# A change to a kernel

A Trainium2 kernel in raw Bass. Each change is traced through the code before it is run; then its result is given, and at the end why.

## The inputs

From the reference program:

~~~python
D_MODEL = 1024
BATCH = 1
SEQ = 256
DEPTH = 2
DEC_BATCH = 1
DEC_SEQ = 512
PAST_LEN = 128
N_MIXERS = 2
D_FF = 2816
FFN_RESIDUAL_WEIGHT = 0.5
CONV_WIDTH = 31
CONV_HALF = CONV_WIDTH // 2
N_HEADS = 8
QK_NOPE_DIM = 128
QK_ROPE_DIM = 64
V_HEAD_DIM = 128
Q_LORA_RANK = 384
KV_LORA_RANK = 256
ROPE_THETA = 10000.0
Q_BLOCK = 128
NORM_EPS = 1e-6
kernel_name = 'hybrid_conformer_mla_encoder'
_drawn_inputs = setup_inputs
def setup_inputs(seed: int = 0) -> dict:
    key = jax.random.key(seed)
    ks = iter(jax.random.split(key, 64))
    def w(shape, fan_in):
        return jax.random.normal(next(ks), shape, jnp.float32) * fan_in ** -0.5
    def g(n):
        return 1.0 + 0.01 * jax.random.normal(next(ks), (n,), jnp.float32)
    def b(n):
        return 0.01 * jax.random.normal(next(ks), (n,), jnp.float32)
    p = {}
    p['x_prompt'] = jax.random.normal(next(ks), (BATCH, SEQ, D_MODEL), jnp.float32)
    p['x_sample'] = jax.random.normal(next(ks), (DEC_BATCH, DEC_SEQ, D_MODEL), jnp.float32)
    def add_ffn(prefix):
        p[prefix + '_pre_g'] = g(D_MODEL)
        p[prefix + '_w_gate'] = w((D_MODEL, D_FF), D_MODEL)
        p[prefix + '_w_up'] = w((D_MODEL, D_FF), D_MODEL)
        p[prefix + '_w_down'] = w((D_FF, D_MODEL), D_FF)
        p[prefix + '_post_g'] = g(D_MODEL)
    add_ffn('l0_ffn1')
    p['l0_mix_pre_g'] = g(D_MODEL)
    p['l0_conv_w_pw1'] = w((D_MODEL, 2 * D_MODEL), D_MODEL)
    p['l0_conv_b_pw1'] = b(2 * D_MODEL)
    p['l0_conv_w_dw'] = w((CONV_WIDTH, D_MODEL), CONV_WIDTH)
    p['l0_conv_b_dw'] = b(D_MODEL)
    p['l0_conv_ln_g'] = g(D_MODEL)
    p['l0_conv_ln_b'] = b(D_MODEL)
    p['l0_conv_w_pw2'] = w((D_MODEL, D_MODEL), D_MODEL)
    p['l0_conv_b_pw2'] = b(D_MODEL)
    p['l0_mix_post_g'] = g(D_MODEL)
    add_ffn('l0_ffn2')
    add_ffn('l1_ffn1')
    p['l1_mix_pre_g'] = g(D_MODEL)
    p['l1_mla_w_dq'] = w((D_MODEL, Q_LORA_RANK), D_MODEL)
    p['l1_mla_q_norm_g'] = g(Q_LORA_RANK)
    p['l1_mla_w_uq'] = w((Q_LORA_RANK, N_HEADS * (QK_NOPE_DIM + QK_ROPE_DIM)), Q_LORA_RANK)
    p['l1_mla_w_dkv'] = w((D_MODEL, KV_LORA_RANK + QK_ROPE_DIM), D_MODEL)
    p['l1_mla_kv_norm_g'] = g(KV_LORA_RANK)
    p['l1_mla_w_uk'] = w((KV_LORA_RANK, N_HEADS * QK_NOPE_DIM), KV_LORA_RANK)
    p['l1_mla_w_uv'] = w((KV_LORA_RANK, N_HEADS * V_HEAD_DIM), KV_LORA_RANK)
    p['l1_mla_w_o'] = w((N_HEADS * V_HEAD_DIM, D_MODEL), N_HEADS * V_HEAD_DIM)
    p['l1_mix_post_g'] = g(D_MODEL)
    add_ffn('l1_ffn2')
    return p
def setup_inputs(seed=0):
    import zlib
    import numpy as np
    out = dict(_drawn_inputs(seed))
    spreads = {}
    factors = {'l0_ffn1_pre_g': 7.749,
     'l0_ffn1_post_g': 8.0,
     'l0_mix_pre_g': 7.321,
     'l0_conv_b_pw1': 4.33,
     'l0_conv_ln_g': 5.233,
     'l0_conv_ln_b': 4.063,
     'l0_mix_post_g': 7.168,
     'l0_ffn2_pre_g': 8.0,
     'l0_ffn2_post_g': 8.0,
     'l1_ffn1_pre_g': 8.0,
     'l1_ffn1_post_g': 8.0,
     'l1_mix_pre_g': 8.0,
     'l1_mla_q_norm_g': 8.0,
     'l1_mla_kv_norm_g': 8.0,
     'l1_mix_post_g': 64.0,
     'l1_ffn2_pre_g': 64.0,
     'l1_ffn2_post_g': 64.0,
     'l0_conv_b_dw': 4.219,
     'l0_conv_b_pw2': 3.575}
    for name, (base, spread) in spreads.items():
        noise = np.random.default_rng([zlib.crc32(name.encode()), seed]).standard_normal(out[name].shape)
        drawn = base * np.exp(spread * noise) if base else spread * noise
        out[name] = __import__('jax').numpy.asarray(drawn.astype(out[name].dtype))
    for name, factor in factors.items():
        out[name] = (out[name] * factor).astype(out[name].dtype)
    return out
~~~

## The kernel

This version passes the check below. Parts that the changes do not touch are left out, as marked.

~~~python
from contextlib import ExitStack
import concourse.bass as bass
from concourse import mybir
F32 = mybir.dt.float32
F32R = mybir.dt.float32r
I32 = mybir.dt.int32
ALU = mybir.AluOpType
ACT = mybir.ActivationFunctionType
AX_X = mybir.AxisListType.X
P = 128
D_MODEL = 1024
KT = D_MODEL // P
D_FF = 2816
PROMPT, SAMPLE = 256, 512
TOK = PROMPT + SAMPLE
HALF = TOK // 2
TT = HALF // P
EPS = 1e-6
CHUNKS = D_FF // P
BLOCKS = ((0, 8), (8, 8), (16, CHUNKS - 16))
RING = 4
UNIT = KT * P
TAPS = 31
PAD = TAPS // 2
SEG = PROMPT + 2 * PAD
PADDED = SEG + SAMPLE + 2 * PAD
CONV_OUT = PADDED - 2 * PAD
HEADS = 8
NOPE, ROPE, VDIM = 128, 64, 128
Q_RANK, KV_RANK = 384, 256
QT, KVT = Q_RANK // P, KV_RANK // P
PAIRS = HEADS // 2
SCALE = float(NOPE + ROPE) ** -0.5
FFN_UNITS = 2 * CHUNKS + KT * len(BLOCKS)
SUBLAYERS = []
# ... lines 36 to 42 left out
UNITS = _unit
VEC = {}
_col = 0
for _name, _n in ([(f"pre{i}", KT) for i in range(6)] + [(f"post{i}", KT) for i in range(6)]
                  + [("b_pw1", 2 * KT), ("b_dw", KT), ("ln_g", KT), ("ln_b", KT), ("b_pw2", KT),
                     ("w_dw", KT * TAPS), ("q_g", QT), ("kv_g", KVT)]):
    VEC[_name] = _col
    _col += _n
VECS = _col
CREDIT = 2
def at(start, count=1):
    return bass.ds(start, count)
def trunk(nc, x_in, weights, vectors, rope_in, ident_in, y_out, stages=len(SUBLAYERS)):
    with ExitStack() as ctx:
        place, spot = [(nc.sbuf_base + 31) // 32 * 32], {}
        def sbuf(name, shape, dt=F32):
            size = 4
            for n in shape[1:]:
                size *= n
            spot[name] = place[0]
            place[0] += (size + 31) // 32 * 32
            return nc.alloc_sbuf_tensor_at(name, shape, dt, offset=spot[name])
        def over(name, shape, offset, dt=F32):
            return nc.alloc_sbuf_tensor_at(name, shape, dt, offset=offset)
        def sem(name):
            return ctx.enter_context(nc.semaphore(name))
        x = sbuf("x", [P, KT, TOK])
        xg = sbuf("xg", [P, 2, KT, TOK], F32R)
# ... lines 71 to 76 left out
        gu = sbuf("gu", [P, 2, 2, HALF])
# ... lines 78 to 82 left out
        r_pre = sbuf("r_pre", [P, 2, HALF])
        mean_w = sbuf("mean_w", [P, P])
        ones_w = sbuf("ones_w", [P, P])
        ident = sbuf("ident", [P, P])
        diag = sbuf("diag", [P, TT, P])
        newton = sbuf("newton", [P, 4, 4 * TT])
        soft = sbuf("soft", [P, 4, 2])
        carrier = sbuf("carrier", [P, 3])
        assert place[0] <= nc.sbuf_usable_end, place[0] - nc.sbuf_usable_end
        cin = over("cin", [P, 2, PADDED], spot["h"])
        cacc = over("cacc", [P, 2, CONV_OUT], spot["h"] + 2 * PADDED * 4)
        KV0, KR = QT, QT + KVT
        v_r = over("v_r", [P, 2, TOK // P, 2 * VDIM], spot["y"], F32R)
        qn_r = over("qn_r", [P, 2, 2, TOK], spot["y"] + TOK // P * 2 * VDIM * 8, F32R)
        kn_r = over("kn_r", [P, 2, 2, TOK], spot["x"], F32R)
        KEYS = SAMPLE // P
        pt_a = [over(f"pt_a{i}", [P, KEYS, 256], spot["x"] + 2 * TOK * 8 + i * KEYS * 1024, F32R) for i in range(2)]
        pt_b = [over(f"pt_b{i}", [P, KEYS, 256], spot["h"] + (i * KT + 6) * TOK * 4, F32R) for i in range(2)]
        pt = [pt_a, pt_b]
        qr_r = over("qr_r", [P, 2, TOK], spot["sq"], F32R)
        rope_tmp = over("rope_tmp", [P, 4, HALF], spot["act_out"])
        table = over("table", [P, 2, TOK], spot["r_post"])
        probs = over("probs", [P, 2, SAMPLE], spot["gu"])
        lat_diag = over("lat_diag", [P, 4, TT, P], spot["act_out"])
        ps = ctx.enter_context(nc.psum_tensor("ps", [P, 8, 512], F32))
        OUT_BANK, SPREAD_BANK, SUM_BANK = 4, 6, 7
        x_kept = nc.dram_tensor("x_kept", (P, KT, TOK), F32, kind="Internal").ap()
        x_loaded, vec_loaded, ident_loaded = sem("x_loaded"), sem("vec_loaded"), sem("ident_loaded")
        w_loaded = [sem(f"w_loaded{s}") for s in range(RING)]
        mean_ready, consts = sem("mean_ready"), sem("consts")
        w_hi, w_split, w_used = sem("w_hi"), sem("w_split"), sem("w_used")
        up_full, scaled, act_done, prod_done = sem("up_full"), sem("scaled"), sem("act_done"), sem("prod_done")
        h_hi, h_done = sem("h_hi"), sem("h_done")
# ... lines 116 to 125 left out
        lat_sq, lat_f = sem("lat_sq"), sem("lat_f")
        proj_full, part_hi, part_done = sem("proj_full"), sem("part_hi"), sem("part_done")
        swapped, rope_part, rotated = sem("swapped"), sem("rope_part"), sem("rotated")
        s_full, s_max, s_nmax, s_exp, s_inv, p_done = (
            sem(n) for n in ("s_full", "s_max", "s_nmax", "s_exp", "s_inv", "p_done"))
        tr_full, pt_hi, pt_done = sem("tr_full"), sem("pt_hi"), sem("pt_done")
        pv_full, o_hi, o_done = sem("pv_full"), sem("o_hi"), sem("o_done")
# ... lines 133 to 135 left out
        def cols(half):
            return slice(half * HALF, (half + 1) * HALF)
        def v(name, k):
            return vec[:, at(VEC[name] + k)]
        def step(b, half, k):
            return (b * 2 + half) * KT + k
        def ffn_items(b):
            return 2 * CHUNKS * sum(kind == "ffn" for kind, *_ in SUBLAYERS[:b])
        def act_items(b):
            return ffn_items(b) + 2 * KT * (b > 1)
        def norm(b, what, half=0):
            base = 4 * b + 2 * (b > 1) + 4 * (b > 4)
            return base + half + {"pre": 0, "inner": 2, "post": 2 + 2 * (b == 1) + 4 * (b == 4)}[what]
        STARTING = ((0, 0), (1, 0), (0, 1), (1, 1))
        STEADY = ((0, 0), (0, 1), (1, 0), (1, 1))
        START_BANKS = (0, 2, OUT_BANK, 2)
        STEADY_BANKS = (0, 2, 0, 2)
        OUTS = tuple((m, half) for m in range(KT) for half in range(2))
        LAST_OUTS = OUTS[:12] + ((6, 0), (7, 0), (6, 1), (7, 1))
        def square_place(half, k):
            if half == 0 and k < 4:
                return gu[:, k // 2, k % 2, :]
            if half == 0 and k < 6:
                return act_out[:, k - 4, :]
            return sq[:, k % 2, :]
        Q_TILES = [(i // 6, (i % 6) * P, (0, PROMPT) if i % 6 < 2 else (PROMPT, SAMPLE)) for i in range(12)]
        LAT_SQ = [gu[:, 0, 0, :], gu[:, 0, 1, :], gu[:, 1, 0, :], gu[:, 1, 1, :], act_out[:, 0, :],
                  act_out[:, 1, :], prod[:, 0, :], prod[:, 1, :], sq[:, 0, :], sq[:, 1, :]]
        LATENTS = QT + KVT
        LAT_PARTS = 2 * (LATENTS + 1)
        PROJ = 13
# ... lines 167 to 175 left out
            def load(u, s):
                sp.wait_ge(w_split, u - (RING - 1))
                sp.dma_start(w_stage[:, at(s), :], weights[at(u), :, :].rearrange("a p n -> p a n")
                             ).then_inc(w_loaded[s], 16)
# ... lines 180 to 195 left out
            def split(u, s, loads):
                pool.wait_ge(w_loaded[s], 16 * loads)
                if not isinstance(u, int) or u >= RING:
                    pool.wait_ge(w_used, u - (RING - 1))
                pool.tensor_tensor(carrier[:, 0:1], carrier[:, 0:1], carrier[:, 0:1], ALU.add)
                pool.tensor_copy(w_ring[:, s, 0, :], w_stage[:, s, :]).then_inc(w_hi, 1)
                pool.wait_ge(w_hi, u + 1)
                pool.tensor_tensor(w_ring[:, s, 1, :], w_stage[:, s, :], w_ring[:, s, 0, :].bitcast(F32),
                                   ALU.subtract).then_inc(w_split, 1)
# ... lines 205 to 213 left out
        def _(pe):
            def mm3(out, w, v, start, stop, release=False):
                mm = pe.matmul(out, w[0], v[0], start=start, stop=False)
                if release:
                    mm.then_inc(w_used, 1)
                pe.matmul(out, w[1], v[0], start=False, stop=False)
                return pe.matmul(out, w[0], v[1], start=False, stop=stop)
            def tile(s, t, n=P):
                return [w_ring[:, s % RING, i, t * P:t * P + n] for i in range(2)]
            def both(t, k, c):
                return [t[:, i, k, c] for i in range(2)]
            def sums(bank, c0, squares, first, last):
                for c in range(TT):
                    mm = pe.matmul(ps[:, bank, c0 + c:c0 + c + 1], squares[:, c * P:(c + 1) * P], ones_w[:, 0:1],
                                   start=first and c == 0, stop=last, skip_group_check=True)
                return mm
            def spread(no, bank=SPREAD_BANK, d=None):
                pe.wait_ge(diag_ready, no + 1)
                pe.matmul(ps[:, bank, 0:HALF], ones_w[:, :], (diag[:, :, :] if d is None else d
                          ).rearrange("p a n -> p (a n)"), start=True, stop=True).then_inc(spread_full, 1)
            def pre_square(b, half, k):
                pe.wait_ge(pre_sq, step(b, half, k) + 1)
                if half == 1 and k == 0:
                    pe.wait_ge(sums_read, norm(b, "pre") + 1)
                mm = sums(SUM_BANK, 0, square_place(half, k), k == 0, k == KT - 1)
                mm.then_inc(pre_sq_used, 1)
            def post_square(b, half):
                pe.wait_ge(acc_done, 2 * b + half + 1)
                sums(SPREAD_BANK, 0, acc[:, half, :], True, True).then_inc(sums_full, 1)
            def up_item(q, bank, s, half, release, starting=None, n=None):
                for k in range(KT):
# ... lines 245 to 263 left out
                    if starting is not None and n == 2 and k >= 2:
                        pre_square(starting, 1, k - 2)
                mm.then_inc(up_full, 1)
                if starting is not None and n == 2:
                    pre_square(starting, 1, KT - 2)
                    pre_square(starting, 1, KT - 1)
            def up_start(b, unit, q):
                for n, (j, half) in enumerate(STARTING):
                    pe.wait_ge(w_split, unit + 2 * j + 2)
                    if n == 2:
                        pe.wait_ge(y_done, SUBLAYERS[b][3] + CREDIT)
                    elif q + n >= 2:
                        pe.wait_ge(scaled, q + n - 1)
                    up_item(q + n, START_BANKS[n], unit + 2 * j, half, n == 3 or (n == 0 and b > 0),
                            starting=b, n=n)
            def up_pair(q, unit, s):
                for n, (j, half) in enumerate(STEADY):
                    if half == 0:
                        pe.wait_ge(w_split, unit + (2 * j + 2))
                    pe.wait_ge(scaled, q + (n - 1))
                    up_item(q, STEADY_BANKS[n], s + 2 * j, half, half == 0)
            def out_items(d, unit, s, src, nk, outs, release_first=True, need=None, last_of=None):
                m0 = outs[0][0]
                for n, (m, half) in enumerate(outs):
# ... lines 288 to 292 left out
                    for k in range(nk):
# ... lines 294 to 297 left out
                        if last_of is not None and (n, k) == (15, nk // 2):
                            spread(norm(last_of, "post", 0))
                    mm.then_inc(out_full, 1)
            def attention(b, unit):
                up_q = SUBLAYERS[b][2] + 4
# ... lines 303 to 307 left out
                for g in range(4):
                    tiles = range(QT) if g < 2 else range(QT, LATENTS)
                    for t in tiles:
                        mm = sums(SUM_BANK, g * TT, LAT_SQ[2 * t + g % 2], t == tiles[0], t == tiles[-1])
                        if g == 0 and t == 0:
                            mm.then_inc(w_used, 1)
                    mm.then_inc(sums_full, 1)
                for g in range(4):
                    spread(norm(b, "inner") + g, g, lat_diag[:, g, :, :])
                with pe.Fori(0, PAIRS) as p:
                    base = unit + 2 * QT
                    s = base % RING
                    for n in range(PROJ):
                        if n == 0:
                            pe.wait_ge(part_done, p * PROJ + LAT_PARTS)
                            pe.wait_ge(o_done, p * 6)
                        elif n > 3:
                            pe.wait_ge(part_done, p * PROJ + (LAT_PARTS + n - 3))
                        bank = n % 4
                        if n in (0, 4, 6, 10):
                            pe.wait_ge(w_split, p * 4 + (base + (0, 4, 6, 10).index(n) + 1))
# ... lines 329 to 342 left out
                        else:
                            for i in range(2):
                                t = (n - 10) * 2 + i
                                for k in range(KVT):
                                    mm = mm3(ps[:, bank, i * 256:(i + 1) * 256],
                                             both(h, KV0 + k, slice(t * P, (t + 1) * P)),
                                             tile(s + 3, 2 * k, 256), k == 0, k == KVT - 1,
                                             release=rel and k == 0 and i == 0)
                        mm.then_inc(proj_full, 1)
                    def scores(i):
                        head, q0, (k0, nk) = Q_TILES[i]
                        if i == 0:
                            pe.wait_ge(part_done, p * PROJ + (LAT_PARTS + PROJ))
                        pe.wait_ge(s_exp, p * 12 + max(i - 1, 0))
                        out = ps[:, 4 + i % 2, 0:nk]
                        qs, ks = slice(q0, q0 + P), slice(k0, k0 + nk)
                        mm3(out, both(qn_r, head, qs), both(kn_r, head, ks), True, False, release=(i == 0))
                        r = slice(head * ROPE, (head + 1) * ROPE)
                        mm3(out, [qr_r[r, j, qs] for j in range(2)], [h[r, j, KR, ks] for j in range(2)],
                            False, True).then_inc(s_full, 1)
                    def transposes(i):
                        head, q0, (k0, nk) = Q_TILES[i]
                        pe.wait_ge(p_done, p * 12 + (i + 1))
                        if i % 2 == 0:
                            pe.wait_ge(pt_done, p * 6 + i // 2)
                        for t in range(nk // P):
                            c = (t % 2) * 256 + (i % 2) * P
                            mm = pe.transpose(ps[:, 6 + t // 2, c:c + P], probs[:, i % 2, t * P:(t + 1) * P],
                                              ident[:, :])
                        mm.then_inc(tr_full, 1)
                    def values(j):
                        head, q0, (k0, nk) = Q_TILES[2 * j]
                        pe.wait_ge(pt_done, p * 6 + (j + 1))
                        if j >= 4:
                            pe.wait_ge(o_done, p * 6 + (j - 3))
                        for t in range(nk // P):
                            mm = mm3(ps[:, j % 4, 0:256],
                                     [v_r[:, i, k0 // P + t, head * VDIM:(head + 1) * VDIM] for i in range(2)],
                                     [pt[j % 2][i][:, t, :] for i in range(2)], t == 0, t == nk // P - 1)
                        mm.then_inc(pv_full, 1)
                    for i in range(14):
                        if i < 12:
                            scores(i)
                        if i >= 3 and i % 2 == 1:
                            values((i - 3) // 2)
                        if 1 <= i < 13:
                            transposes(i - 1)
            pe.wait_ge(mean_ready, 3)
            pe.wait_ge(ident_loaded, 16)
            for b, (kind, unit, q, d) in enumerate(todo):
                up_start(b, unit, q)
                if kind == "ffn":
                    for n, (c0, nc_) in enumerate(BLOCKS):
# ... lines 396 to 406 left out
                elif kind == "conv":
                    with pe.Fori(1, KT // 2) as i:
                        up_pair(i * 4 + q, i * 4 + unit, unit)
                    for k in range(KT):
                        pe.wait_ge(conv_done, k + 1)
                        for half in range(2):
                            mm = pe.matmul(ps[:, SPREAD_BANK + half, 0:HALF], mean_w[:, :], y[:, k, cols(half)],
                                           start=(k == 0), stop=(k == KT - 1))
                    mm.then_inc(mean_full, 1)
                    for half in range(2):
                        for k in range(KT):
# ... lines 418 to 424 left out
                else:
                    attention(b, unit)
                    pe.wait_ge(o_done, 6 * PAIRS)
                    ub = unit + 2 * QT + 4 * PAIRS
                    out_items(d, ub, ub, xg, KT, LAST_OUTS, release_first=False, last_of=b)
# ... lines 430 to 432 left out
        def _(act):
            def input_hi(b, half, k):
                if b == 0:
                    act.wait_ge(x_loaded, 16)
                else:
                    act.wait_ge(x_done, step(b - 1, half, k) + 1)
                act.activation(xg[:, 0, k, cols(half)], x[:, k, cols(half)], ACT.Copy,
                               scale=v(f"pre{b}", k)).then_inc(xg_hi, 1)
            def input_square(b, half, k):
                if half == 1:
                    act.wait_ge(pre_sq_used, step(b, half, k) - 1)
                act.activation(square_place(half, k), x[:, k, cols(half)], ACT.Square).then_inc(pre_sq, 1)
            def output_square(d, n, m, half):
                act.wait_ge(y_done, d + (n + 1 + CREDIT))
                act.activation(sq[:, n % 2, :], y[:, m, cols(half)], ACT.Square).then_inc(sq_done, 1)
            def ffn_item(q, g, par, c, half):
                act.wait_ge(scaled, q + 1)
                act.activation(act_out[:, par, :], gu[:, par, 0, :], ACT.Silu).then_inc(act_done, 1)
                act.wait_ge(prod_done, g + 1)
                act.activation(h[:, 0, at(c), cols(half)], prod[:, par:par + 1, :], ACT.Copy).then_inc(h_hi, 1)
            def conv_item(q, par, c):
                act.wait_ge(scaled, q + 1)
                act.activation(carrier[:, 1 + par:2 + par], gu[:, par, 1, 0:1], ACT.Copy)
                act.activation(act_out[:, par, :], gu[:, par, 1, :], ACT.Sigmoid,
                               bias=v("b_pw1", c + KT)).then_inc(act_done, 1)
            def start(b, d):
                for k in range(KT - 2):
# ... lines 460 to 475 left out
            def swap(src, half):
                for g in range(4):
                    to = g ^ 1
                    ins = act.activation(rope_tmp[32 * to:32 * to + 32, 0, :], src[32 * g:32 * g + 32],
                                         ACT.Copy)
                ins.then_inc(swapped, 1)
            def attention(b, q):
# ... lines 483 to 492 left out
                for n in range(2 * LATENTS):
                    act.wait_ge(lat_f, n + 1)
                    act.activation(h[:, 0, n // 2, cols(n % 2)], prod[:, n % 2, :], ACT.Copy).then_inc(part_hi, 1)
                act.wait_ge(part_done, 2 * LATENTS)
                for half in range(2):
                    if half == 1:
                        act.wait_ge(part_done, 2 * LATENTS + 1)
                    swap(y[:, KR, cols(half)], half)
                    act.wait_ge(rotated, half + 1)
                    act.activation(h[:, 0, KR, cols(half)], rope_tmp[:, 3, :], ACT.Copy).then_inc(part_hi, 1)
                act.wait_ge(x_saved, 16)
                act.wait_ge(part_done, LAT_PARTS)
                with act.Fori(0, PAIRS) as p:
                    for n in range(PROJ):
                        act.wait_ge(proj_full, p * PROJ + (n + 1))
                        bank, half = n % 4, n % 2
                        if n < 4:
                            act.activation(qn_r[:, 0, n // 2, cols(half)], ps[:, bank, 0:HALF], ACT.Copy
                                           ).then_inc(part_hi, 1)
                        elif n < 6:
                            act.wait_ge(part_done, p * PROJ + (LAT_PARTS + n))
                            swap(ps[:, bank, 0:HALF], half)
                            act.wait_ge(rotated, p * 2 + (n - 4 + 3))
# ... lines 516 to 521 left out
                            act.activation(v_r[:, 0, t:t + 2, :],
                                           ps[:, bank, :].rearrange("p (a n) -> p a n", a=2), ACT.Copy
                                           ).then_inc(part_hi, 1)
                    def expo(i):
                        nk = Q_TILES[i][2][1]
                        act.wait_ge(s_nmax, p * 12 + (i + 1))
                        act.wait_ge(tr_full, p * 12 + max(i - 1, 0))
                        act.activation(probs[:, i % 2, 0:nk], ps[:, 4 + i % 2, 0:nk], ACT.Exp,
                                       bias=soft[:, 1, i % 2:i % 2 + 1], scale=SCALE,
                                       accum_out=soft[:, 2, i % 2:i % 2 + 1]).then_inc(s_exp, 1)
                    def turned(j):
                        nk = Q_TILES[2 * j][2][1]
                        act.wait_ge(tr_full, p * 12 + (2 * j + 2))
                        act.wait_ge(pv_full, p * 6 + max(j - 1, 0))
                        for g in range(nk // 256):
                            ins = act.activation(pt[j % 2][0][:, 2 * g:2 * g + 2, :],
                                                 ps[:, 6 + g, :].rearrange("p (a n) -> p a n", a=2), ACT.Copy)
                        ins.then_inc(pt_hi, 1)
                    def output(j):
                        head, q0, _ = Q_TILES[2 * j]
                        act.wait_ge(pv_full, p * 6 + (j + 1))
                        act.activation(xg[:, 0, at(p * 2 + head), q0:q0 + 256], ps[:, j % 4:j % 4 + 1, 0:256],
                                       ACT.Copy).then_inc(o_hi, 1)
                    for i in range(16):
                        if i < 12:
                            expo(i)
                        if i >= 2 and i % 2 == 0 and i < 14:
                            turned((i - 2) // 2)
                        if i >= 5 and i % 2 == 1:
                            output((i - 5) // 2)
                act.wait_ge(o_done, 6 * PAIRS)
                act.dma_start(x[:, :, :], x_kept).then_inc(x_back, 16)
            act.wait_ge(vec_loaded, 16)
            start(0, 0)
            for b, (kind, unit, q, d) in enumerate(todo):
                g = ffn_items(b)
# ... lines 558 to 567 left out
                elif kind == "conv":
# ... lines 569 to 579 left out
                    for n in range(2 * KT):
# ... lines 581 to 584 left out
                        act.activation(act_out[:, k % 2, :], prod[:, k % 2, :], ACT.Silu,
                                       bias=v("ln_b", k)).then_inc(ln_act, 1)
                        act.wait_ge(ln_act, n + 1)
                        act.activation(xg[:, 0, k, cols(half)], act_out[:, k % 2, :], ACT.Copy).then_inc(ln_hi, 1)
                else:
                    attention(b, q)
# ... lines 591 to 598 left out
        def _(dve):
            steps = [0]
            def stepped(ins):
                steps[0] += 1
                ins.then_inc(newton_step, 1)
                dve.wait_ge(newton_step, steps[0])
            def read_sums(src, c0, n, count):
                dve.tensor_scalar(newton[:, 0, c0:c0 + n], src, 1.0 / count, EPS, ALU.mult, ALU.add
                                  ).then_inc(sums_read, 1)
            def inverse_root(n):
                v_, r, a, b_ = (newton[:, i, 0:n] for i in range(4))
                stepped(dve.tensor_scalar(a.bitcast(I32), v_.bitcast(I32), 1, None, ALU.logical_shift_right))
                stepped(dve.tensor_scalar(r.bitcast(I32), a.bitcast(I32), -1.0, float(0x5F3759DF),
                                          ALU.mult, ALU.add))
                for _ in range(3):
                    stepped(dve.scalar_tensor_tensor(a, r, -0.5, r, ALU.mult, ALU.mult))
                    stepped(dve.tensor_tensor(b_, a, v_, ALU.mult))
                    stepped(dve.scalar_tensor_tensor(r, b_, 1.5, r, ALU.add, ALU.mult))
            def diagonals(to, c0):
                for c in range(TT):
                    ins = dve.tensor_scalar(to[:, c, :], ident[:, :], newton[:, 1, c0 + c:c0 + c + 1], None, ALU.mult)
                ins.then_inc(diag_ready, 1)
            copied = [0]
            def take_spread(no, out):
                dve.wait_ge(spread_full, no + 1)
                dve.tensor_copy(out, ps[:, SPREAD_BANK, 0:HALF]).then_inc(rms_done, 1)
                copied[0] += 1
                dve.wait_ge(rms_done, copied[0])
            def pre_read(b, half):
                dve.wait_ge(pre_sq_used, step(b, half, KT - 1) + 1)
                read_sums(ps[:, SUM_BANK, 0:TT], 0, TT, D_MODEL)
                dve.wait_ge(sums_read, norm(b, "pre", half) + 1)
            def pre_rms(b, half):
                inverse_root(TT)
                diagonals(diag, 0)
                take_spread(norm(b, "pre", half), r_pre[:, half, :])
            def post_rms(b, half):
                no = norm(b, "post", half)
                dve.wait_ge(sums_full, 2 * b + 4 * (b > 3) + half + 1)
                read_sums(ps[:, SPREAD_BANK, 0:TT], 0, TT, D_MODEL)
                dve.wait_ge(sums_read, no + 1)
                inverse_root(TT)
                diagonals(diag, 0)
                take_spread(no, r_post[:, half, :])
            def input_lo(b, half, k):
                dve.wait_ge(xg_hi, step(b, half, k) + 1)
                dve.scalar_tensor_tensor(xg[:, 1, k, cols(half)], x[:, k, cols(half)], v(f"pre{b}", k),
                                         xg[:, 0, k, cols(half)].bitcast(F32), ALU.mult, ALU.subtract
                                         ).then_inc(xg_done, 1)
# ... lines 648 to 669 left out
            def scale_item(kind, q, bank, par, j, half):
                dve.wait_ge(up_full, q + 1)
                dst = y[:, 2 * j:2 * j + 2, cols(half)] if kind == "mla" else gu[:, par, :, :]
                dve.tensor_tensor(dst, ps[:, bank:bank + 2, 0:HALF],
                                  r_pre[:, half:half + 1, :].broadcast_to([P, 2, HALF]), ALU.mult
                                  ).then_inc(scaled, 1)
            def ffn_item(a, g, par, c, half):
                dve.wait_ge(act_done, a + 1)
                dve.tensor_tensor(prod[:, par, :], act_out[:, par, :], gu[:, par, 1, :], ALU.mult
                                  ).then_inc(prod_done, 1)
                dve.wait_ge(h_hi, g + 1)
                dve.tensor_tensor(h[:, 1, at(c), cols(half)], prod[:, par:par + 1, :],
                                  h[:, 0, at(c), cols(half)].bitcast(F32), ALU.subtract).then_inc(h_done, 1)
            def take_out(d, n, m, half, first, bias=None):
                dve.wait_ge(out_full, d + (n + 1))
                dst = y[:, at(m), cols(half)]
                src = ps[:, OUT_BANK + n % 2:OUT_BANK + n % 2 + 1, 0:HALF]
                if bias is not None:
                    dve.tensor_scalar(dst, src, bias, None, ALU.add).then_inc(y_done, 1)
                elif first:
                    dve.tensor_copy(dst, src).then_inc(y_done, 1)
                else:
                    dve.tensor_tensor(dst, dst, src, ALU.add).then_inc(y_done, 1)
            def sum_square(b, n, m, half):
                dve.wait_ge(sq_done, 2 * KT * b + n + 1)
                if m == 0:
                    ins = dve.tensor_copy(acc[:, half, :], sq[:, n % 2, :])
                else:
                    ins = dve.tensor_tensor(acc[:, half, :], acc[:, half, :], sq[:, n % 2, :], ALU.add)
                if m == KT - 1:
                    ins.then_inc(acc_done, 1)
# ... lines 701 to 720 left out
            def glu(a, par, c, half, slot):
                dve.wait_ge(act_done, a + 1)
                spans = (((0, PROMPT, PAD), (PROMPT, HALF, SEG + PAD)) if half == 0
                         else ((0, HALF, SEG + PAD + HALF - PROMPT),))
                for f, t, to in spans:
                    dve.scalar_tensor_tensor(cin[:, slot, to:to + t - f], gu[:, par, 0, f:t], v("b_pw1", c),
                                             act_out[:, par, f:t], ALU.add, ALU.mult).then_inc(conv_in, 1)
# ... lines 728 to 746 left out
            def layer_norm():
# ... lines 748 to 752 left out
                def ln_lo(n):
                    half, k = n // KT, n % KT
                    dve.wait_ge(ln_hi, n + 1)
                    dve.tensor_tensor(xg[:, 1, k, cols(half)], act_out[:, k % 2, :],
                                      xg[:, 0, k, cols(half)].bitcast(F32), ALU.subtract).then_inc(ln_split, 1)
                for n in range(2 * KT):
# ... lines 759 to 769 left out
                    dve.scalar_tensor_tensor(prod[:, k % 2, :], y[:, k, cols(half)], v("ln_g", k),
                                             ps[:, SPREAD_BANK + half, 0:HALF], ALU.mult, ALU.mult).then_inc(ln_done, 1)
                    if n >= 1:
                        ln_lo(n - 1)
                ln_lo(2 * KT - 1)
            def rotate(src, half, n, put_lo):
                dve.wait_ge(swapped, n + 1)
                dve.tensor_tensor(rope_tmp[:, 1, :], src, table[:, 0, cols(half)], ALU.mult).then_inc(rope_part, 1)
                dve.tensor_tensor(rope_tmp[:, 2, :], rope_tmp[:, 0, :], table[:, 1, cols(half)], ALU.mult
                                  ).then_inc(rope_part, 1)
                dve.wait_ge(rope_part, n * 2 + 2)
                dve.tensor_tensor(rope_tmp[:, 3, :], rope_tmp[:, 1, :], rope_tmp[:, 2, :], ALU.add
                                  ).then_inc(rotated, 1)
            def attention(b, q):
# ... lines 784 to 788 left out
                for g in range(2):
                    dve.tensor_copy(newton[:, 3, g:g + 1], ident[:, 0:1]).then_inc(sums_read, 1)
                dve.wait_ge(sums_read, norm(b, "inner") + 4)
                inverse_root(4 * TT)
                for g in range(4):
                    diagonals(lat_diag[:, g, :, :], g * TT)
                dve.wait_ge(spread_full, norm(b, "inner") + 4)
                def lat_lo(n):
                    dve.wait_ge(part_hi, n + 1)
                    dve.tensor_tensor(h[:, 1, n // 2, cols(n % 2)], prod[:, n % 2, :],
                                      h[:, 0, n // 2, cols(n % 2)].bitcast(F32), ALU.subtract
                                      ).then_inc(part_done, 1)
                for n in range(2 * LATENTS):
                    t, half = n // 2, n % 2
                    gamma = v("q_g", t) if t < QT else v("kv_g", t - QT)
                    if n >= 2:
                        dve.wait_ge(part_done, n - 1)
                    dve.scalar_tensor_tensor(prod[:, half, :], y[:, t, cols(half)], gamma,
                                             ps[:, 2 * (t >= QT) + half, 0:HALF], ALU.mult, ALU.mult
                                             ).then_inc(lat_f, 1)
                    if n >= 1:
                        lat_lo(n - 1)
                lat_lo(2 * LATENTS - 1)
                dve.wait_ge(table_loaded, 16)
                for half in range(2):
                    rotate(y[:, KR, cols(half)], half, half, None)
                    dve.wait_ge(part_hi, 2 * LATENTS + half + 1)
                    dve.tensor_tensor(h[:, 1, KR, cols(half)], rope_tmp[:, 3, :],
                                      h[:, 0, KR, cols(half)].bitcast(F32), ALU.subtract).then_inc(part_done, 1)
                dve.wait_ge(x_saved, 16)
                with dve.Fori(0, PAIRS) as p:
                    for n in range(PROJ):
                        bank, half = n % 4, n % 2
                        if n in (4, 5):
                            dve.wait_ge(proj_full, p * PROJ + (n + 1))
                            rotate(ps[:, bank, 0:HALF], half, p * 2 + (n - 2), None)
                        dve.wait_ge(part_hi, p * PROJ + (LAT_PARTS + n + 1))
                        src = ps[:, bank, 0:HALF]
                        if n < 4:
# ... lines 828 to 833 left out
                        else:
                            t = (n - 10) * 2
                            hi, lo = (v_r[:, i, t:t + 2, :] for i in range(2))
                            src = ps[:, bank, :].rearrange("p (a n) -> p a n", a=2)
                        dve.tensor_tensor(lo, src, hi.bitcast(F32), ALU.subtract).then_inc(part_done, 1)
                    def row_max(i):
                        nk, s = Q_TILES[i][2][1], i % 2
                        dve.wait_ge(s_full, p * 12 + (i + 1))
                        dve.tensor_reduce(soft[:, 0, s:s + 1], ps[:, 4 + s, 0:nk], AX_X, ALU.max).then_inc(s_max, 1)
                        dve.wait_ge(s_max, p * 12 + (i + 1))
                        dve.tensor_scalar(soft[:, 1, s:s + 1], soft[:, 0, s:s + 1], -SCALE, None, ALU.mult
                                          ).then_inc(s_nmax, 1)
                    def divide(i):
                        nk, s = Q_TILES[i][2][1], i % 2
                        dve.wait_ge(s_exp, p * 12 + (i + 1))
                        dve.reciprocal(soft[:, 3, s:s + 1], soft[:, 2, s:s + 1]).then_inc(s_inv, 1)
                        dve.wait_ge(s_inv, p * 12 + (i + 1))
                        dve.tensor_scalar(probs[:, s, 0:nk], probs[:, s, 0:nk], soft[:, 3, s:s + 1], None,
                                          ALU.mult).then_inc(p_done, 1)
                    def turned(j):
                        nk = Q_TILES[2 * j][2][1]
                        dve.wait_ge(pt_hi, p * 6 + (j + 1))
                        for g in range(nk // 256):
                            ins = dve.tensor_tensor(pt[j % 2][1][:, 2 * g:2 * g + 2, :],
                                                    ps[:, 6 + g, :].rearrange("p (a n) -> p a n", a=2),
                                                    pt[j % 2][0][:, 2 * g:2 * g + 2, :].bitcast(F32),
                                                    ALU.subtract)
                        ins.then_inc(pt_done, 1)
                    def output(j):
                        head, q0, _ = Q_TILES[2 * j]
                        dve.wait_ge(o_hi, p * 6 + (j + 1))
                        dve.tensor_tensor(xg[:, 1, at(p * 2 + head), q0:q0 + 256], ps[:, j % 4:j % 4 + 1, 0:256],
                                          xg[:, 0, at(p * 2 + head), q0:q0 + 256].bitcast(F32), ALU.subtract
                                          ).then_inc(o_done, 1)
                    for i in range(17):
                        if i < 12:
                            row_max(i)
                        if 1 <= i < 13:
                            divide(i - 1)
                        if i >= 3 and i % 2 == 1 and i < 15:
                            turned((i - 3) // 2)
                        if i >= 6 and i % 2 == 0:
                            output((i - 6) // 2)
            dve.wait_ge(vec_loaded, 16)
            dve.tensor_scalar(half_post[:, :], vec[:, VEC["post0"]:VEC["post0"] + 6 * KT], 0.5, None,
                              ALU.mult).then_inc(consts, 1)
            dve.wait_ge(ident_loaded, 16)
            for i in range(CREDIT):
                dve.memset(acc[:, i, :], 0.0).then_inc(y_done, 1)
# ... lines 883 to 945 left out
WEIGHT_SETS = (("ffn", "l0_ffn1_"), ("conv", "l0_conv_"), ("ffn", "l0_ffn2_"),
               ("ffn", "l1_ffn1_"), ("mla", "l1_mla_"), ("ffn", "l1_ffn2_"))
PRE = ("l0_ffn1_pre_g", "l0_mix_pre_g", "l0_ffn2_pre_g", "l1_ffn1_pre_g", "l1_mix_pre_g", "l1_ffn2_pre_g")
POST = tuple(n.replace("_pre_", "_post_") for n in PRE)
def kernel(**inputs):
# ... lines 951 to 954 left out
    def tiles(w, m):
        return w[:, m * P:(m + 1) * P].reshape(-1, P, P).transpose(1, 0, 2)
    units = np.zeros((UNITS, P, KT, P), np.float32)
    u = 0
    def put(t):
        nonlocal u
        units[u, :, :t.shape[1]] = t
        u += 1
# ... lines 963 to 997 left out
    def column(name, t):
        t = t.reshape(-1, P).T
        vectors[:, VEC[name]:VEC[name] + t.shape[1]] = t
# ... lines 1001 to 1018 left out
    args = [nc.dram_tensor(n, t.shape, F32, kind="ExternalInput").ap() for n, t in arrays.items()]
    out = nc.dram_tensor("y_out", (P, KT, TOK), F32, kind="ExternalOutput").ap()
# ... lines 1021 to 1025 left out
~~~

## The check

Each version is built for the chip and then run in the instruction-level simulator with its race detector on. The run must end, and the outputs must be finite and agree with the reference within bounds. A version can fail by a data race, a semaphore race, a deadlock, NaN or inf, wrong values, a read of memory that it has not written, or a refusal by the build. The simulator fills memory that was never written with NaN and refuses most reads of bytes that still belong to an earlier tile. The race detector takes semaphore waits and drains, with what follows from them, as order. Queue order serves between TensorE's matmuls and transposes, except in the row-tile case below; on another engine it does not order a compute instruction's write after an earlier compute instruction's read, whatever the distance. It also counts as data races, when nothing orders them, two engines on one PSUM bank and 32-partition quadrant, reads included; two matmuls from different row tiles of one tiling mode into one bank and quadrant; and two Pool instructions in which different Q7 cores both read or both write the same 16 partitions, the cores being counted from each operand's start partition. A wait on an engine's compute instruction covers its earlier compute instructions. Most reads of SBUF or PSUM bytes last written under another tensor's name are refused, padding included.

## Change 1, to the kernel above

~~~diff
--- before.py
+++ after.py
@@ -50,6 +50,7 @@
     _col += _n
 VECS = _col
 CREDIT = 2
+SCORE_BUFS = 3
 def at(start, count=1):
     return bass.ds(start, count)
 def trunk(nc, x_in, weights, vectors, rope_in, ident_in, y_out, stages=len(SUBLAYERS)):
@@ -86,7 +87,7 @@
         ident = sbuf("ident", [P, P])
         diag = sbuf("diag", [P, TT, P])
         newton = sbuf("newton", [P, 4, 4 * TT])
-        soft = sbuf("soft", [P, 4, 2])
+        soft = sbuf("soft", [P, 4, SCORE_BUFS])
         carrier = sbuf("carrier", [P, 3])
         assert place[0] <= nc.sbuf_usable_end, place[0] - nc.sbuf_usable_end
         cin = over("cin", [P, 2, PADDED], spot["h"])
@@ -102,10 +103,12 @@
         qr_r = over("qr_r", [P, 2, TOK], spot["sq"], F32R)
         rope_tmp = over("rope_tmp", [P, 4, HALF], spot["act_out"])
         table = over("table", [P, 2, TOK], spot["r_post"])
-        probs = over("probs", [P, 2, SAMPLE], spot["gu"])
+        probs = over("probs", [P, SCORE_BUFS, SAMPLE], spot["gu"])
         lat_diag = over("lat_diag", [P, 4, TT, P], spot["act_out"])
         ps = ctx.enter_context(nc.psum_tensor("ps", [P, 8, 512], F32))
         OUT_BANK, SPREAD_BANK, SUM_BANK = 4, 6, 7
+        SCORE_BANKS = (4, 5, 3)
+        LAT_BANKS = (0, 1, 4, 5)
         x_kept = nc.dram_tensor("x_kept", (P, KT, TOK), F32, kind="Internal").ap()
         x_loaded, vec_loaded, ident_loaded = sem("x_loaded"), sem("vec_loaded"), sem("ident_loaded")
         w_loaded = [sem(f"w_loaded{s}") for s in range(RING)]
@@ -313,13 +316,13 @@
                             mm.then_inc(w_used, 1)
                     mm.then_inc(sums_full, 1)
                 for g in range(4):
-                    spread(norm(b, "inner") + g, g, lat_diag[:, g, :, :])
+                    spread(norm(b, "inner") + g, LAT_BANKS[g], lat_diag[:, g, :, :])
                 with pe.Fori(0, PAIRS) as p:
                     base = unit + 2 * QT
                     s = base % RING
                     for n in range(PROJ):
                         if n == 0:
-                            pe.wait_ge(part_done, p * PROJ + LAT_PARTS)
+                            pe.wait_ge(part_done, 2 * QT)
                             pe.wait_ge(o_done, p * 6)
                         elif n > 3:
                             pe.wait_ge(part_done, p * PROJ + (LAT_PARTS + n - 3))
@@ -353,8 +356,8 @@
                         head, q0, (k0, nk) = Q_TILES[i]
                         if i == 0:
                             pe.wait_ge(part_done, p * PROJ + (LAT_PARTS + PROJ))
-                        pe.wait_ge(s_exp, p * 12 + max(i - 1, 0))
-                        out = ps[:, 4 + i % 2, 0:nk]
+                        pe.wait_ge(s_exp, p * 12 + max(i - 2, 0))
+                        out = ps[:, SCORE_BANKS[i % SCORE_BUFS], 0:nk]
                         qs, ks = slice(q0, q0 + P), slice(k0, k0 + nk)
                         mm3(out, both(qn_r, head, qs), both(kn_r, head, ks), True, False, release=(i == 0))
                         r = slice(head * ROPE, (head + 1) * ROPE)
@@ -367,26 +370,26 @@
                             pe.wait_ge(pt_done, p * 6 + i // 2)
                         for t in range(nk // P):
                             c = (t % 2) * 256 + (i % 2) * P
-                            mm = pe.transpose(ps[:, 6 + t // 2, c:c + P], probs[:, i % 2, t * P:(t + 1) * P],
+                            mm = pe.transpose(ps[:, 6 + t // 2, c:c + P], probs[:, i % SCORE_BUFS, t * P:(t + 1) * P],
                                               ident[:, :])
                         mm.then_inc(tr_full, 1)
                     def values(j):
                         head, q0, (k0, nk) = Q_TILES[2 * j]
                         pe.wait_ge(pt_done, p * 6 + (j + 1))
-                        if j >= 4:
-                            pe.wait_ge(o_done, p * 6 + (j - 3))
+                        if j >= 2:
+                            pe.wait_ge(o_done, p * 6 + (j - 1))
                         for t in range(nk // P):
-                            mm = mm3(ps[:, j % 4, 0:256],
+                            mm = mm3(ps[:, j % 2, 0:256],
                                      [v_r[:, i, k0 // P + t, head * VDIM:(head + 1) * VDIM] for i in range(2)],
                                      [pt[j % 2][i][:, t, :] for i in range(2)], t == 0, t == nk // P - 1)
                         mm.then_inc(pv_full, 1)
-                    for i in range(14):
+                    for i in range(16):
                         if i < 12:
                             scores(i)
-                        if i >= 3 and i % 2 == 1:
-                            values((i - 3) // 2)
-                        if 1 <= i < 13:
-                            transposes(i - 1)
+                        if 2 <= i < 14:
+                            transposes(i - 2)
+                        if i >= 5 and i % 2 == 1:
+                            values((i - 5) // 2)
             pe.wait_ge(mean_ready, 3)
             pe.wait_ge(ident_loaded, 16)
             for b, (kind, unit, q, d) in enumerate(todo):
@@ -501,7 +504,6 @@
                     act.wait_ge(rotated, half + 1)
                     act.activation(h[:, 0, KR, cols(half)], rope_tmp[:, 3, :], ACT.Copy).then_inc(part_hi, 1)
                 act.wait_ge(x_saved, 16)
-                act.wait_ge(part_done, LAT_PARTS)
                 with act.Fori(0, PAIRS) as p:
                     for n in range(PROJ):
                         act.wait_ge(proj_full, p * PROJ + (n + 1))
@@ -525,10 +527,11 @@
                     def expo(i):
                         nk = Q_TILES[i][2][1]
                         act.wait_ge(s_nmax, p * 12 + (i + 1))
-                        act.wait_ge(tr_full, p * 12 + max(i - 1, 0))
-                        act.activation(probs[:, i % 2, 0:nk], ps[:, 4 + i % 2, 0:nk], ACT.Exp,
-                                       bias=soft[:, 1, i % 2:i % 2 + 1], scale=SCALE,
-                                       accum_out=soft[:, 2, i % 2:i % 2 + 1]).then_inc(s_exp, 1)
+                        act.wait_ge(tr_full, p * 12 + max(i - 2, 0))
+                        s = i % SCORE_BUFS
+                        act.activation(probs[:, s, 0:nk], ps[:, SCORE_BANKS[s], 0:nk], ACT.Exp,
+                                       bias=soft[:, 1, s:s + 1], scale=SCALE,
+                                       accum_out=soft[:, 2, s:s + 1]).then_inc(s_exp, 1)
                     def turned(j):
                         nk = Q_TILES[2 * j][2][1]
                         act.wait_ge(tr_full, p * 12 + (2 * j + 2))
@@ -540,15 +543,15 @@
                     def output(j):
                         head, q0, _ = Q_TILES[2 * j]
                         act.wait_ge(pv_full, p * 6 + (j + 1))
-                        act.activation(xg[:, 0, at(p * 2 + head), q0:q0 + 256], ps[:, j % 4:j % 4 + 1, 0:256],
+                        act.activation(xg[:, 0, at(p * 2 + head), q0:q0 + 256], ps[:, j % 2:j % 2 + 1, 0:256],
                                        ACT.Copy).then_inc(o_hi, 1)
-                    for i in range(16):
+                    for i in range(17):
                         if i < 12:
                             expo(i)
-                        if i >= 2 and i % 2 == 0 and i < 14:
-                            turned((i - 2) // 2)
-                        if i >= 5 and i % 2 == 1:
-                            output((i - 5) // 2)
+                        if i >= 3 and i % 2 == 1 and i < 15:
+                            turned((i - 3) // 2)
+                        if i >= 6 and i % 2 == 0:
+                            output((i - 6) // 2)
                 act.wait_ge(o_done, 6 * PAIRS)
                 act.dma_start(x[:, :, :], x_kept).then_inc(x_back, 16)
             act.wait_ge(vec_loaded, 16)
@@ -804,7 +807,7 @@
                     if n >= 2:
                         dve.wait_ge(part_done, n - 1)
                     dve.scalar_tensor_tensor(prod[:, half, :], y[:, t, cols(half)], gamma,
-                                             ps[:, 2 * (t >= QT) + half, 0:HALF], ALU.mult, ALU.mult
+                                             ps[:, LAT_BANKS[2 * (t >= QT) + half], 0:HALF], ALU.mult, ALU.mult
                                              ).then_inc(lat_f, 1)
                     if n >= 1:
                         lat_lo(n - 1)
@@ -837,14 +840,14 @@
                             src = ps[:, bank, :].rearrange("p (a n) -> p a n", a=2)
                         dve.tensor_tensor(lo, src, hi.bitcast(F32), ALU.subtract).then_inc(part_done, 1)
                     def row_max(i):
-                        nk, s = Q_TILES[i][2][1], i % 2
+                        nk, s = Q_TILES[i][2][1], i % SCORE_BUFS
                         dve.wait_ge(s_full, p * 12 + (i + 1))
-                        dve.tensor_reduce(soft[:, 0, s:s + 1], ps[:, 4 + s, 0:nk], AX_X, ALU.max).then_inc(s_max, 1)
+                        dve.tensor_reduce(soft[:, 0, s:s + 1], ps[:, SCORE_BANKS[s], 0:nk], AX_X, ALU.max).then_inc(s_max, 1)
                         dve.wait_ge(s_max, p * 12 + (i + 1))
                         dve.tensor_scalar(soft[:, 1, s:s + 1], soft[:, 0, s:s + 1], -SCALE, None, ALU.mult
                                           ).then_inc(s_nmax, 1)
                     def divide(i):
-                        nk, s = Q_TILES[i][2][1], i % 2
+                        nk, s = Q_TILES[i][2][1], i % SCORE_BUFS
                         dve.wait_ge(s_exp, p * 12 + (i + 1))
                         dve.reciprocal(soft[:, 3, s:s + 1], soft[:, 2, s:s + 1]).then_inc(s_inv, 1)
                         dve.wait_ge(s_inv, p * 12 + (i + 1))
@@ -862,18 +865,18 @@
                     def output(j):
                         head, q0, _ = Q_TILES[2 * j]
                         dve.wait_ge(o_hi, p * 6 + (j + 1))
-                        dve.tensor_tensor(xg[:, 1, at(p * 2 + head), q0:q0 + 256], ps[:, j % 4:j % 4 + 1, 0:256],
+                        dve.tensor_tensor(xg[:, 1, at(p * 2 + head), q0:q0 + 256], ps[:, j % 2:j % 2 + 1, 0:256],
                                           xg[:, 0, at(p * 2 + head), q0:q0 + 256].bitcast(F32), ALU.subtract
                                           ).then_inc(o_done, 1)
-                    for i in range(17):
+                    for i in range(18):
                         if i < 12:
                             row_max(i)
                         if 1 <= i < 13:
                             divide(i - 1)
-                        if i >= 3 and i % 2 == 1 and i < 15:
-                            turned((i - 3) // 2)
-                        if i >= 6 and i % 2 == 0:
-                            output((i - 6) // 2)
+                        if i >= 4 and i % 2 == 0 and i < 16:
+                            turned((i - 4) // 2)
+                        if i >= 7 and i % 2 == 1:
+                            output((i - 7) // 2)
             dve.wait_ge(vec_loaded, 16)
             dve.tensor_scalar(half_post[:, :], vec[:, VEC["post0"]:VEC["post0"] + 6 * KT], 0.5, None,
                               ALU.mult).then_inc(consts, 1)
~~~

### Trace

1. The hunks, in the diff's order:
 - `SCORE_BUFS = 3` is a new constant.
 - `soft` grows from [P,4,2] to [P,4,3].
 - `probs` grows to three slots over `spot["gu"]`. New `SCORE_BANKS = (4, 5, 3)` and `LAT_BANKS = (0, 1, 4, 5)`.
 - PE: inner spreads go to `LAT_BANKS[g]`; the `n == 0` wait on `part_done` becomes `2 * QT`.
 - PE `scores`: `s_exp` wait is `max(i - 2, 0)`, with the rotated bank.
 - PE `transposes` takes `i % SCORE_BUFS`; `values` uses bank `j % 2` and waits `o_done` `j - 1`; the loop has 16 trips.
 - ACT: `act.wait_ge(part_done, LAT_PARTS)` goes; `expo` has three slots; `output` uses `j % 2`; the loop has 17 trips.
 - DVE: the latent read uses `LAT_BANKS`; `row_max` and `divide` use three slots; `output` uses `j % 2`; the loop has 18 trips.

2. Space and overlay. `soft` goes from 32 to 48 bytes, padded to 64: 32 bytes more. The total cannot be formed, since some allocations are left out. `probs` is 3*512*4 = 6144 bytes, and `gu` is 2*2*384*4 = 6144, so slot 2 ends exactly at the end of `gu`.

3. Who else uses slot 2, which covers `gu[1,0,256:]` and `gu[1,1,:]`? `LAT_SQ` entries 2 and 3 are read there by PE `sums`. The first write is `expo(2)`, after `s_nmax` 3, which follows `s_full` 3 from a later PE instruction. After attention, `gu` is next written by ACT squares behind `x_done` or DVE scales behind `up_full`, both downstream of the transposes. Each `probs` slot is written by `expo(i)` over 0:nk before `divide` and `transposes` read 0:nk. No stale name is read.

4. Latent banks. Spreads g = 0..3 write banks 0, 1, 4, 5. DVE reads t < 3 from 0 and 1, and t = 3, 4 from `LAT_BANKS[2 + half]` = 4, 5. These match. Earlier readers of banks 4 and 5 are DVE copies of a former sublayer and the scale of start item 2; each precedes the diagonals on DVE, and `spread` waits `diag_ready`. Closed.

5. Early projection at p = 0. PE now starts n = 0 at `part_done` 6. Do the latents exist? The sixth increment is `lat_lo(5)`, so h tiles 0 to 2, hi and lo, in both halves are complete; n = 0..3 produce the query parts that use those tiles (some lines of this loop are left out; `2 * QT` matches the q part). Are banks 0 to 3 free? Banks 0 and 1 were read by `lat_f` for n = 0..5, earlier on DVE than `lat_lo(5)`. Banks 2 and 3 no longer hold spreads, and their scale reads precede the diagonals. DVE may still be reading banks 4 and 5, which PE does not write yet. From n = 4 the wait is 13 or more, beyond all 12 latent parts.

6. The same wait at p = 1, 2, 3 is already met. What then protects banks 0 to 3? `pe.wait_ge(o_done, p * 6)`: the sixth DVE output of the trip is after every projection read, every `row_max` and both value reads. `expo(11)`, an ACT reader of bank 3, precedes ACT `output(5)`, whose `o_hi` DVE awaited. So the new score bank 3 is covered too.

7. The removed ACT wait. ACT's first write in the loop is `qn_r[:, 0, n // 2, ...]`. `qn_r` starts 12288 bytes into `y`, which is y tile 4 at 3072 bytes a tile; tiles 4 and 5 are the last latent and KR. May DVE still read them? Tile 4 ended with `act.wait_ge(part_done, 2 * LATENTS)`, still present. KR half 1 is read by DVE in `rotate`, before the `rotated` increment; ACT waits `rotated` 2. ACT's own swap reads of KR are ordered too, by `swapped` to DVE and `rotated` back. The remaining DVE work, h lo from `rope_tmp[3]`, touches neither `qn_r` nor anything ACT writes for n < 4. The next swap, at n = 4, waits `part_done` 16. `x_saved` still stands before the writes over `x`. Ordered without the deleted line.

8. Score slots. scores(0), (1), (2) write banks 4, 5, 3; the first waits `part_done` 25, so projection n = 11 has left bank 3. scores(3) reuses bank 4 after `s_exp` 1, i.e. `expo(0)`, which itself follows `row_max(0)`. scores(11) uses bank 3 after `s_exp` 9, i.e. `expo(8)`. At p = 1, i = 0 waits 12. Row tiles: head 1 uses rows 64 to 127 from i = 6, in bank 4 last written by scores(3); `s_exp` 4 covers that.

9. `probs` and `soft` slots. `expo(i)` waits `tr_full` i - 2, which is `transposes(i-3)`, the last reader of its slot. `row_max(i)` overwrites `soft[0]` and `soft[1]`: `s_full` i+1 implies `expo(i-3)` and, through it, the negation that read `soft[0]`. `expo(i)` overwrites `soft[2]`: DVE's `divide(i-3)` came before `row_max(i)`, which it awaits. The reciprocal overwrites `soft[3]` on the same engine: `s_exp` i+1 implies `tr_full` i-2, hence `p_done` i-2, the multiply that read it. For i < 3 in later trips, `tr_full` p*12 does the same.

10. Value banks. values(2) takes bank 0 after `o_done` 1, which follows both the ACT and the DVE read by output(0). values(5) takes bank 1 after `o_done` 4, output(3). ACT output(j) and DVE output(j-1) may overlap, but on different banks; within one j, `o_hi` separates them. `pt[j % 2]` is still guarded by `pv_full` j - 1.

11. Loop coverage. PE values run at i = 5, 7, ..., 15: j = 0..5; transposes at 2..13: 0..11. ACT turned at 3..13 and output at 6..16: 0..5 each. DVE turned at 4..14 and output at 7..17: 0..5 each. All these increments per trip remain 12 or 6.

12. Does the new lag close a cycle? Start: scores 0, 1, 2; row_max(1) allows divide(0), so transposes(0) at PE trip 2 proceeds. scores(3) needs `expo(0)`, available. Middle, j = 2: PE trip 9 runs scores(9), needing `expo(6)`; transposes(7), needing divide(7) at DVE trip 8; then values(2), needing `pt_done` 3 from DVE trip 8 and `o_done` 1 from DVE trip 7. Output(0) on DVE needs ACT output(0) at ACT trip 6, which needs values(0) at PE trip 5. DVE trip 8 needs scores(8), already issued, and ACT turned(2) at ACT trip 7, which needs transposes(5) at PE trip 7. Every dependency points to an earlier stage. End: transposes(11) at PE 13, ACT turned(5) at 13, DVE at 14, values(5) at 15, outputs at 16 and 17. No cycle.

13. After attention, `o_done` 24 precedes the output items and the next sublayer's use of banks 2 to 5; the ACT reads of bank 3 lie behind it. Banks 6 and 7 keep their `pt_done` guard on even transposes.

14. Operands: the reductions, exponentials and copies keep their engines and dtypes; the PSUM slices stay within one bank of 512 words. The riskiest access is ACT's first `qn_r` write over y's KR tile without the deleted wait; `act.wait_ge(rotated, half + 1)` closes it. The forecast is a pass, with residual doubt in the left-out projection lines and the space total.

Verdict before the run: it passes the check (chance of passing: 90 in 100).

### Result

The version passed the check.

## Why change 1 passed

A near version failed with a data race:

~~~text
PsumBankConflict: PSUM bank conflict (core 0): DVE READ(ps) and the earlier PE WRITE(ps) both use PSUM bank 2, partitions 0-31, and nothing orders them: the earlier instruction is PE instruction #11346 and engine DVE is only synchronized with PE instructions through #11326.
Prior Instruction I-7017 :  PE Matmult out=[dt.float32@ps_set+1024:[[4096, 128], [1, 384]]] in=[dt.float32r@h_51_set:[[12288, 128], [1, 384]], dt.float32r@w_ring_53_set+5504:[[8192, 128], [1, 128]]] start_tensor_calc=False stop_tensor_calc=False tile_size=(128, 128) tile_position=(0, 0) 
[cut]
~~~

From that version to this one:

~~~diff
--- before.py
+++ after.py
@@ -109,4 +109,5 @@
         OUT_BANK, SPREAD_BANK, SUM_BANK = 4, 6, 7
         SCORE_BANKS = (4, 5, 3)
+        LAT_BANKS = (0, 1, 4, 5)
         x_kept = nc.dram_tensor("x_kept", (P, KT, TOK), F32, kind="Internal").ap()
         x_loaded, vec_loaded, ident_loaded = sem("x_loaded"), sem("vec_loaded"), sem("ident_loaded")
@@ -316,5 +317,5 @@
                     mm.then_inc(sums_full, 1)
                 for g in range(4):
-                    spread(norm(b, "inner") + g, g, lat_diag[:, g, :, :])
+                    spread(norm(b, "inner") + g, LAT_BANKS[g], lat_diag[:, g, :, :])
                 with pe.Fori(0, PAIRS) as p:
                     base = unit + 2 * QT
@@ -807,5 +808,5 @@
                         dve.wait_ge(part_done, n - 1)
                     dve.scalar_tensor_tensor(prod[:, half, :], y[:, t, cols(half)], gamma,
-                                             ps[:, 2 * (t >= QT) + half, 0:HALF], ALU.mult, ALU.mult
+                                             ps[:, LAT_BANKS[2 * (t >= QT) + half], 0:HALF], ALU.mult, ALU.mult
                                              ).then_inc(lat_f, 1)
                     if n >= 1:
~~~

The easiest break is the projection starting early. `pe.wait_ge(part_done, 2 * QT)` lets PE enter n = 0 to 3, which write banks 0 to 3, after 6 of the 12 latent parts. DVE is then still reading the spread inverse roots of the kv tiles.

In the near version those spreads sat in banks 2 and 3. The message shows PE `Matmult` I-7017 writing `ps_set+1024`, which is bank 2 (2 × 512 words), 384 wide, with an `h` operand. That fits a projection. The conflicting DVE read is likely `scalar_tensor_tensor` with `2 * (t >= QT) + half`, since the message does not print it.

`LAT_BANKS = (0, 1, 4, 5)` moves the kv spreads, and their reads, to banks n = 0 to 3 never writes. Banks 0 and 1 are safe because `lat_lo(5)`, the sixth `part_done` increment, comes after `lat_f` n = 0 to 5 on DVE. From n = 4 the wait is at least 13. Before the change, `part_done` at `LAT_PARTS` = 12 protected banks 2 and 3.

The deciding rule is in the message and in the Trainium skill's PSUM page: two engines on one bank and quadrant need order. For later pairs, `pe.wait_ge(o_done, p * 6)` guards the banks, score bank 3 included.

The trace in hindsight. The forecast was right. Step 5 decided it, with step 4's bank matching: it set `part_done` 6 against `lat_lo(5)` and kept DVE's remaining reads in banks 4 and 5. Step 5's operands for n = 0 to 3 rested partly on left-out projection lines, and step 3's account of `gu` after attention partly on the left-out parts of `start`. The pass settles, in the simulator, step 14's doubt about the projection lines, and, at the build, the one about the space total. A chip was not run.

To carry over. When a wait is lowered so that TensorE starts a phase earlier, list every PSUM bank the early matmuls write and check that no other engine still has reads of an earlier phase in those banks beyond the new count.
